# A change to a kernel

A Trainium2 kernel in Tile. Each change is traced through the code before it is run; then its result is given, and at the end why.

## The inputs

From the reference program:

~~~python
D_MODEL = 1024
BATCH = 1
SEQ = 1024
DEPTH = 1
HEAD_DIM = 64
ROPE_THETA = 10000.0
NORM_EPS = 1e-6
NEG_INF = -1e30
FORCE_SCORE = 1e9
DIFF_HEADS = 4
DIFF_VDIM = 2 * HEAD_DIM
DIFF_Q_BLOCK = 128
NSA_HEADS = 8
NSA_KV_GROUPS = 2
NSA_HPG = NSA_HEADS // NSA_KV_GROUPS
CMP_LEN = 32
CMP_STRIDE = 16
CMP_HIDDEN = 4 * HEAD_DIM
SEL_LEN = 64
SEL_TOPK = 16
WINDOW = 512
NSA_Q_BLOCK = 64
D_FF = int(math.ceil(8 * D_MODEL / 3 / 256)) * 256
DIFF_QK = DIFF_HEADS * 2 * HEAD_DIM
DIFF_V = DIFF_HEADS * DIFF_VDIM
NSA_Q = NSA_HEADS * HEAD_DIM
NSA_KV = NSA_KV_GROUPS * HEAD_DIM
NSA_GATES = 3 * NSA_HEADS
MERGE_GATES = 2 * D_MODEL
IN_SPLITS = (DIFF_QK, DIFF_QK, DIFF_V, NSA_Q, NSA_KV, NSA_KV, NSA_KV, NSA_KV, NSA_KV, NSA_KV, NSA_GATES, MERGE_GATES)
IN_DIM = sum(IN_SPLITS)
A_WIDTH = DIFF_V
B_WIDTH = NSA_HEADS * HEAD_DIM
kernel_name = "hybrid_diffattn_nsa_block"
_drawn_inputs = setup_inputs
def setup_inputs(seed: int = 0) -> dict:
    key = jax.random.key(seed)
    ks = jax.random.split(key, 22)
    def nrm(k, shape, scale):
        return jax.random.normal(k, shape, jnp.float32) * scale
    return {
        "x": nrm(ks[0], (BATCH, SEQ, D_MODEL), 1.0),
        "positions": jnp.tile(jnp.arange(SEQ, dtype=jnp.int32)[None, :], (BATCH, 1)),
        "attn_norm_g": 1.0 + nrm(ks[1], (DEPTH, D_MODEL), 0.02),
        "w_in": nrm(ks[2], (DEPTH, D_MODEL, IN_DIM), D_MODEL ** -0.5),
        "diff_lambda": nrm(ks[3], (DEPTH, 4, HEAD_DIM), 0.1),
        "diff_subln_g": 1.0 + nrm(ks[4], (DEPTH, DIFF_VDIM), 0.02),
        "cmp_pe_k": nrm(ks[5], (DEPTH, CMP_LEN, HEAD_DIM), 0.1),
        "cmp_pe_v": nrm(ks[6], (DEPTH, CMP_LEN, HEAD_DIM), 0.1),
        "cmp_k_w1": nrm(ks[7], (DEPTH, CMP_LEN * HEAD_DIM, CMP_HIDDEN), (CMP_LEN * HEAD_DIM) ** -0.5),
        "cmp_k_w2": nrm(ks[8], (DEPTH, CMP_HIDDEN, HEAD_DIM), CMP_HIDDEN ** -0.5),
        "cmp_v_w1": nrm(ks[9], (DEPTH, CMP_LEN * HEAD_DIM, CMP_HIDDEN), (CMP_LEN * HEAD_DIM) ** -0.5),
        "cmp_v_w2": nrm(ks[10], (DEPTH, CMP_HIDDEN, HEAD_DIM), CMP_HIDDEN ** -0.5),
        "w_branch_a": nrm(ks[11], (DEPTH, A_WIDTH, D_MODEL), A_WIDTH ** -0.5),
        "w_branch_b": nrm(ks[12], (DEPTH, B_WIDTH, D_MODEL), B_WIDTH ** -0.5),
        "w_out": nrm(ks[13], (DEPTH, D_MODEL, D_MODEL), D_MODEL ** -0.5),
        "ffn_norm_g": 1.0 + nrm(ks[14], (DEPTH, D_MODEL), 0.02),
        "w_gate": nrm(ks[15], (DEPTH, D_MODEL, D_FF), D_MODEL ** -0.5),
        "w_up": nrm(ks[16], (DEPTH, D_MODEL, D_FF), D_MODEL ** -0.5),
        "w_down": nrm(ks[17], (DEPTH, D_FF, D_MODEL), D_FF ** -0.5),
        "final_norm_g": 1.0 + nrm(ks[18], (D_MODEL,), 0.02),
    }
def setup_inputs(seed=0):
    import zlib
    import numpy as np
    out = dict(_drawn_inputs(seed))
    spreads = {}
    factors = {'attn_norm_g': 3.133,
     'diff_lambda': 8.0,
     'diff_subln_g': 6.299,
     'cmp_pe_k': 8.0,
     'cmp_pe_v': 3.65,
     'cmp_k_w1': 2.866,
     'cmp_k_w2': 2.907,
     'ffn_norm_g': 4.174,
     'final_norm_g': 2.9}
    for name, (base, spread) in spreads.items():
        noise = np.random.default_rng([zlib.crc32(name.encode()), seed]).standard_normal(out[name].shape)
        drawn = base * np.exp(spread * noise) if base else spread * noise
        out[name] = jnp.asarray(drawn.astype(out[name].dtype))
    for name, factor in factors.items():
        out[name] = (out[name] * factor).astype(out[name].dtype)
    return out
~~~

## The kernel

This version passes the check below. Parts that the changes do not touch are left out, as marked.

~~~python
import math
from contextlib import ExitStack
import concourse.bass as bass
import concourse.tile as tile
from concourse import mybir
from concourse._compat import with_exitstack
F32 = mybir.dt.float32
R = mybir.dt.float32r
I32 = mybir.dt.int32
BF = mybir.dt.bfloat16
AF = mybir.ActivationFunctionType
OP = mybir.AluOpType
AX = mybir.AxisListType.X
PSUM = bass.MemoryType.PSUM
S = 1024
OPTB = lambda br, j: False
SCA = lambda br, j: False
JORD = (3, 0, 2, 1)
MGF = lambda n, N: N * ((n + 1) / N) ** 1.0
TK = dict(schedule_with_timeline_sim=True)
D = 1024
NT = S // 128
KD = D // 128
HD = 64
DH = 4
NH = 8
NC = 63
DFF = 2816
NF = DFF // 128
EPS = 1e-6
BIG = 1e30
LAM_INIT = 0.8 - 0.6 * math.exp(-0.3 * 0)
QSCALE = -(HD ** -0.5)
COL_DQ, COL_DK, COL_DV, COL_NQ = 0, 512, 1024, 1536
COL_KC, COL_KS, COL_GATE, COL_MG = 2048, 2304, 2816, 2840
INV_FREQ = [1.0, 0.7498942017555237, 0.5623413324356079, 0.4216965138912201, 0.3162277638912201,
# ... lines 37 to 43 left out
def pieces(value, bits, n):
    out, rest = [], value
    for _ in range(n):
        e = math.floor(math.log2(rest)) - bits + 1
        p = math.floor(rest / 2.0 ** e) * 2.0 ** e
        out.append(p)
        rest -= p
    return out
def bcast_rows(ap, n, extra=()):
    return bass.AP(tensor=ap.tensor, offset=ap.offset, ap=[[0, 128], [1, n]])
@with_exitstack
def hybrid_block(ctx: ExitStack, tc: tile.TileContext, x, positions, attn_norm_g, w_in, diff_lambda,
                 diff_subln_g, cmp_pe_k, cmp_pe_v, cmp_k_w1, cmp_k_w2, cmp_v_w1, cmp_v_w2, w_branch_a,
                 w_branch_b, w_out, ffn_norm_g, w_gate, w_up, w_down, final_norm_g, out):
    nc = tc.nc
    V, A, G, T = nc.vector, nc.scalar, nc.gpsimd, nc.tensor
    x, out = x[0], out[0]
    w_in, w_branch_a, w_branch_b, w_out = w_in[0], w_branch_a[0], w_branch_b[0], w_out[0]
    w_gate, w_up, w_down = w_gate[0], w_up[0], w_down[0]
    mg_dram = [tc.dram_tile((128, S), F32, name="mgd%d" % i) for i in range(2 * KD)]
    ya_dram = [tc.dram_tile((128, S), F32, name="yad%d" % i) for i in range(DH)]
    def pool(name, bufs=1, **kw):
        return tc.tile_pool(name=name, bufs=bufs, reuse_waits="tile", **kw)
    const = ctx.enter_context(pool("const"))
    ident = const.tile([128, 128], F32, name="ident")
    G.memset(ident, 0.0)
    G.affine_select(ident, ident, pattern=[[-1, 128]], compare_op=OP.not_equal, fill=1.0, base=0,
                    channel_multiplier=1)
    causal = const.tile([128, 128], F32, name="causal")
    winmask = const.tile([128, 128], F32, name="winmask")
    G.memset(causal, 0.0)
    G.affine_select(causal, causal, pattern=[[-1, 128]], compare_op=OP.is_ge, fill=BIG, base=0,
                    channel_multiplier=1)
    G.memset(winmask, 0.0)
    G.affine_select(winmask, winmask, pattern=[[1, 128]], compare_op=OP.is_gt, fill=BIG, base=0,
                    channel_multiplier=-1)
    epst = const.tile([128, 1], F32, name="epst")
    V.memset(epst, EPS)
    identb = const.tile([128, 128], BF, name="identb")
    causalb = const.tile([128, 128], BF, name="causalb")
    winb = const.tile([128, 128], BF, name="winb")
    G.tensor_copy(identb, ident)
    G.tensor_copy(causalb, causal)
    G.tensor_copy(winb, winmask)
    def mm3(ps, pairs):
        n = len(pairs)
        for i, ((ah, al), (bh, bl)) in enumerate(pairs):
            T.matmul(ps, ah, bh, start=(i == 0), stop=False)
            T.matmul(ps, ah, bl, start=False, stop=False)
            last = T.matmul(ps, al, bh, start=False, stop=(i == n - 1))
        return last
    def rsqrt(pool, shape, ss, scale, name):
        a = pool.tile(shape, F32, name=name + "_a", bufs=2)
        r = pool.tile(shape, F32, name=name + "_r", bufs=2)
        t = pool.tile(shape, F32, name=name + "_t", bufs=2)
        A.activation(t, ss, AF.Sqrt, scale=scale, bias=epst)
        V.tensor_scalar(a, ss, scale, EPS, op0=OP.mult, op1=OP.add)
# ... lines 101 to 109 left out
    def norm_transpose(pool, psum, ptag, srcs, gain, dst_h, dst_l, tcol, eng=G, ubufs=2, ss=None):
        n = len(srcs)
        known = ss is not None
        if not known:
            ss = pool.tile([128, 2], F32, name="ss", bufs=2)[:, :n]
        sq = pool.tile([128, D], F32, name="sq", bufs=1) if eng is G else None
        us = [pool.tile([128, D], F32, name="u", bufs=ubufs) for _ in srcs]
        for i, src in enumerate(srcs):
            if eng is G:
                G.tensor_mul(us[i], src, gain)
            if not known:
                A.activation(sq if eng is G else us[i], src, AF.Square, accum_out=ss[:, i:i + 1])
        r = rsqrt(pool, [128, n], ss, 1.0 / D, "nrm%d" % n)
        for i, (src, u) in enumerate(zip(srcs, us)):
# ... lines 124 to 126 left out
            else:
                V.scalar_tensor_tensor(u, src, ri, gain, op0=OP.mult, op1=OP.mult)
            tp = psum.tile([128, KD, 128], F32, name=ptag, bufs=2)
            for k in range(KD):
                T.transpose(tp[:, k, :], u[:, k * 128:(k + 1) * 128], ident)
            hs = dst_h[:, :, tcol:tcol + 128]
            A.activation(hs, tp, AF.Copy)
            V.tensor_sub(dst_l[:, :, tcol:tcol + 128], tp, hs)
            tcol += 128
    att = ctx.enter_context(ExitStack())
    pst = att.enter_context(ExitStack())
    psum = pst.enter_context(pool("psumd", space=PSUM))
    early = ExitStack()
    ac = early.enter_context(pool("ac"))
    uh = ac.tile([128, KD, S], R, name="uh")
    ul = ac.tile([128, KD, S], R, name="ul")
    ropeC = ac.tile([128, NT, 2, HD], F32, name="ropeC")
    ropeS = ac.tile([128, NT, 2, HD], F32, name="ropeS")
    nlam = ac.tile([128, 1], F32, name="nlam")
    gsub = ac.tile([128, 128], F32, name="gsub")
    work = early.enter_context(pool("work", bufs=2))
    pcfg = {"tr": 1, "mm": 1}
    pst_last = [None]
    def tr_tile():
        return psum.tile([128, 4, 128], F32, name="tr", bufs=pcfg["tr"])
    def mm_tile(n):
        t = psum.tile([128, 512], F32, name="mm", bufs=pcfg["mm"])
        return t[:, :n]
    def s_tile():
        return psum.tile([128, 1024], F32, name="s", bufs=2)
    def chunks(w):
        return [(c, min(512, w - c)) for c in range(0, w, 512)]
    def load_weights(wp, parts, cap, rawbufs=1):
        width = sum(n for _, n in parts)
        whs, wls = [], []
        for k0 in range(0, KD, 2):
            if k0 % 4 == 0:
                raw = wp.tile([128, 4, cap], F32, name="pw_raw", bufs=rawbufs)[:, :, :width]
                c = 0
                for c0, n in parts:
                    nc.sync.dma_start(raw[:, :, c:c + n], w_in[k0 * 128:(k0 + 4) * 128, c0:c0 + n].rearrange(
                        "(k p) n -> p k n", p=128))
                    c += n
            rk = raw[:, k0 % 4:k0 % 4 + 2]
            wh = wp.tile([128, 2, cap], R, name="pw_h%d" % k0)[:, :, :width]
            wl = wp.tile([128, 2, cap], R, name="pw_l%d" % k0)[:, :, :width]
            V.tensor_copy(wh, rk)
            V.tensor_sub(wl, rk, wh)
            whs += [wh[:, 0], wh[:, 1]]
            wls += [wl[:, 0], wl[:, 1]]
        return whs, wls
    def project(w, tb, n):
        ps = mm_tile(n)
        ts = slice(tb * 128, (tb + 1) * 128)
        pst_last[0] = mm3(ps, [((uh[:, k, ts], ul[:, k, ts]), (w[0][k], w[1][k])) for k in range(KD)])
        return ps
    def rope_parts(ps, shape, C, Sn):
        n = math.prod(shape)
        v1 = work.tile([128, 256], F32, name="t1")[:, :n]
        v2 = work.tile([128, 256], F32, name="t2")[:, :n]
        if len(shape) == 3:
            v1, v2, pv = [v.rearrange("p (a b c) -> p a b c", a=shape[0], b=shape[1]) for v in (v1, v2, ps)]
        else:
            v1, v2, pv = [v.rearrange("p (a c) -> p a c", a=shape[0]) for v in (v1, v2, ps)]
        V.tensor_mul(v1, pv, C)
        V.tensor_mul(v2[..., 0:32], pv[..., 32:64], Sn[..., 0:32])
        V.tensor_mul(v2[..., 32:64], pv[..., 0:32], Sn[..., 32:64])
        return v1, v2
    def split_pair(dst, src, eng=V):
        hi = dst[..., 0, :]
        eng.tensor_copy(hi.bitcast(R), src)
        eng.tensor_sub(dst[..., 1, :], src, hi)
    def flat(ap):
        return ap.rearrange("p a b -> p (a b)")
    dwx = ExitStack()
    dw = dwx.enter_context(pool("dw"))
    def head_weights(h):
        return load_weights(dw, [(COL_DQ + h * 128, 128), (COL_DK + h * 128, 128), (COL_DV + h * 128, 128)], 384,
                            rawbufs=2)
    with pool("setup", side="right") as sp:
        posi = sp.tile([128, NT], I32, name="posi")
        nc.scalar.dma_start(posi, positions[0].rearrange("(t p) -> p t", p=128))
        xts = [sp.tile([128, D], F32, name="xt", bufs=4)]
        nc.sync.dma_start(xts[0], x[0:128, :])
        gB = sp.tile([128, D], F32, name="gB")
        nc.scalar.dma_start(gB, bcast_rows(attn_norm_g[0], D))
        warm = sp.tile([128, 1], F32, name="warm")
        V.memset(warm, 1.0)
        A.activation(warm, warm, AF.Sqrt)
        inv = sp.tile([128, 32], F32, name="inv")
        for i, f in enumerate(INV_FREQ):
            G.memset(inv[:, i:i + 1], f)
        pos = sp.tile([128, NT], F32, name="pos")
        V.tensor_copy(pos, posi)
        sh = [128, NT, 32]
        ang = sp.tile(sh, F32, name="ang")
        kk = sp.tile(sh, F32, name="kk")
        kb = sp.tile(sh, F32, name="kb")
        magic = 1.5 * 2.0 ** 23
        def cycles(dst, src):
            V.tensor_scalar(dst, src, 1.0 / (2.0 * math.pi), magic, op0=OP.mult, op1=OP.add)
            V.tensor_scalar(dst, dst, magic, None, op0=OP.subtract)
        def rope_angles():
# ... lines 230 to 251 left out
        for tbs in ((0,), (1,), (2, 3), (4, 5), (6, 7)):
            for tb in tbs:
                if tb > 0:
                    xts.append(sp.tile([128, D], F32, name="xt", bufs=4))
                    nc.sync.dma_start(xts[tb], x[tb * 128:(tb + 1) * 128, :])
            if tbs[0] == 1:
                w0 = head_weights(0)
            norm_transpose(sp, psum, "s", [xts[tb] for tb in tbs], gB, uh, ul, tbs[0] * 128,
                           V if tbs[0] < 2 else G, ubufs=3)
            if tbs[0] == 1:
                rope_angles()
    with pool("da", bufs=2) as da, pool("mgp") as mgp:
        st = {}
        def d_project(n):
            h, i = divmod(n, NT)
            if i == 0:
                st["w"] = w0 if h == 0 else head_weights(h)
                st["kT", h] = da.tile([128, 2, S], R, name="kT")
                st["vv", h] = da.tile([128, NT, 2, 128], R, name="vv")
# ... lines 271 to 274 left out
            t1, t2 = rope_parts(ps[:, :256], (2, 2, HD), ropeC[:, i, :, None, :].to_broadcast(shp),
                                ropeS[:, i, :, None, :].to_broadcast(shp))
            A.activation(vv[:, i, 0], ps[:, 256:384], AF.Copy)
            V.tensor_sub(vv[:, i, 1], ps[:, 256:384], vv[:, i, 0])
            qd = da.tile([128, 2, 2, HD], F32, name="qd")
            for d_ in range(2):
                G.tensor_add(qd[:, :, d_], t1[:, 0], t2[:, 0])
            kf = da.tile([128, 2, HD], F32, name="kf")
            G.tensor_add(kf, t1[:, 1], t2[:, 1])
            ks = da.tile([128, 2, 2, HD], F32, name="ks")
            split_pair(ks, kf, G)
            st["qk", n] = (qd, ks)
        def d_transpose(n):
# ... lines 288 to 293 left out
            qh = da.tile([128, 2, 128], R, name="qh")
            ql = da.tile([128, 2, 128], R, name="ql")
# ... lines 296 to 299 left out
        def d_scores(n):
            h, i = divmod(n, NT)
            W = (i + 1) * 128
            qh, ql = st.pop(("q", n))
            kT = st["kT", h]
            mn = da.tile([128, 2], F32, name="mn")
            sm = da.tile([128, 2], F32, name="sm")
            rc = da.tile([128, 2], F32, name="rc")
            p0 = da.tile([128, S], F32, name="p0")[:, :W]
# ... lines 309 to 325 left out
        def d_values(n):
            h, i = divmod(n, NT)
            p0 = st.pop(("p", n))
            if i == 0:
                st["y", h] = (da.tile([128, NT, 128], F32, name="yraw"), da.tile([128, NT], F32, name="yss"))
            yraw, yss = st["y", h]
            o = psum.tile([128, 256], F32, name="o", bufs=1)
            parts = []
            for b0 in range(0, i + 1, 4):
# ... lines 335 to 338 left out
                ah = da.tile([128, 4, 128], R, name="ah")
                al = da.tile([128, 4, 128], R, name="al")
# ... lines 341 to 348 left out
            ot = da.tile([128, 128], F32, name="ot")
# ... lines 350 to 352 left out
        def d_norm(h):
            yraw, yss = st.pop(("y", h))
            rs = rsqrt(da, [128, NT], yss, 1.0 / 128, "sub")
            V.tensor_scalar(rs, rs, 1.0 - LAM_INIT, None, op0=OP.mult)
            for i in range(NT):
                V.scalar_tensor_tensor(yraw[:, i], yraw[:, i], rs[:, i:i + 1], gsub, op0=OP.mult, op1=OP.mult)
            nc.gpsimd.dma_start(ya_dram[h], flat(yraw))
        def lam_scalar():
            lam = da.tile([128, 4, HD], F32, name="lam", bufs=1)
            nc.gpsimd.dma_start(flat(lam), bcast_rows(diff_lambda[0], 4 * HD))
            nc.gpsimd.dma_start(gsub, bcast_rows(diff_subln_g[0], 128))
            lp = da.tile([128, 2, HD], F32, name="lp", bufs=1)
            ls = da.tile([128, 2], F32, name="ls", bufs=1)
            V.tensor_mul(lp, lam[:, 0:4:2, :], lam[:, 1:4:2, :])
            V.tensor_reduce(ls, lp, op=OP.add, axis=AX)
            A.activation(ls, ls, AF.Exp)
            V.tensor_sub(nlam, ls[:, 1:2], ls[:, 0:1])
            V.tensor_scalar(nlam, nlam, -LAM_INIT, None, op0=OP.add)
        def merge_unit(u):
            blk, half = divmod(u, 2)
            if half == 0:
                raw = mgp.tile([128, KD, 128], F32, name="mg_raw")
                wh = mgp.tile([128, KD, 128], R, name="mg_h", bufs=2)
                wl = mgp.tile([128, KD, 128], R, name="mg_l", bufs=2)
                c0 = COL_MG + blk * 128
                nc.sync.dma_start(raw, w_in[:, c0:c0 + 128].rearrange("(k p) n -> p k n", p=128))
                V.tensor_copy(wh, raw)
                V.tensor_sub(wl, raw, wh)
                st["mg"] = (wh, wl)
            wh, wl = st["mg"]
            hs = slice(half * 512, half * 512 + 512)
            with tc.issue_after(st["last"].ins):
                ps = psum.tile([128, 512], F32, name="mg", bufs=1)
                mm3(ps, [((wh[:, k], wl[:, k]), (uh[:, k, hs], ul[:, k, hs])) for k in range(KD)])
            mst = mgp.tile([128, 512], F32, name="mg_st", bufs=2)
            A.activation(mst, ps, AF.Copy)
            nc.gpsimd.dma_start(mg_dram[blk][:, hs], mst)
        N = DH * NT
        mg_done = [0]
        def mg_target(n):
            return int(MGF(n, N) + 1e-6)
        for n in range(-2, N):
# ... lines 395 to 404 left out
            if n >= 0:
                while mg_done[0] < mg_target(n):
                    merge_unit(mg_done[0])
                    mg_done[0] += 1
                if n >= NT and n % NT == 0:
                    d_norm(n // NT - 1)
        d_norm(DH - 1)
    dwx.close()
    pst.close()
    pst = att.enter_context(ExitStack())
    psum = pst.enter_context(pool("psumk", space=PSUM))
    pcfg.update(tr=3, mm=5)
    nks = att.enter_context(pool("nks", side="right"))
    gates = nks.tile([128, NT, 24], F32, name="gates")
    kC = nks.tile([128, 2, 2, HD], R, name="kC")
    vC = nks.tile([128, 2, 2, 128], R, name="vC")
    cmask = nks.tile([128, NT, HD], BF, name="cmask")
    nka = att.enter_context(pool("nka", side="right"))
    kNs, vNs = [], []
    def kv_tiles(pl, j):
        vNs.append(pl.tile([128, NT, 2, 2, HD], R, name="vN%d" % j))
        kNs.append(pl.tile([128, 2, 2, S], R, name="kN%d" % j))
# ... lines 427 to 432 left out
    pe = cp.tile([128, 2, 2, HD], F32, name="pe")
    for j, src in enumerate((cmp_pe_k, cmp_pe_v)):
        for var in range(2):
            nc.gpsimd.dma_start(pe[:, j, var, :], bass.AP(
                tensor=src.tensor, offset=src.offset + var * 16 * HD, ap=[[0, 8], [HD, 16], [1, HD]]))
    cm32 = cp.tile([128, NT, HD], F32, name="cm32")
    G.memset(cm32, 0.0)
    G.affine_select(cm32, cm32, pattern=[[128, NT], [-16, HD]], compare_op=OP.is_ge, fill=BIG, base=-31,
                    channel_multiplier=1)
    G.tensor_copy(cmask, cm32)
    xC = cp.tile([128, 2, 2, 2, 2, S // 2], R, name="xC")
    def pipelined(first, second, items, lag=1):
        buf = []
        for it in items:
            buf.append((it, first(it)))
            if len(buf) > lag:
                second(*buf.pop(0))
        for b in buf:
            second(*b)
    kst = {}
    def k_project(it):
# ... lines 454 to 458 left out
        ps = project(kst["w"], tb, 280 if kind == "c" else 256)
        sh = [128, 2, HD]
        if kind == "q":
# ... lines 462 to 464 left out
            qf = work2.tile([128, 4, HD], F32, name="xf")
            G.tensor_add(qf, t1, t2)
            qs = work2.tile([128, 4, 2, HD], F32, name="xs", bufs=4)
# ... lines 468 to 472 left out
        if kind == "kv":
            kd = work2.tile([128, 2, 2, HD], F32, name="xc")
            for d_ in range(2):
                G.tensor_add(kd[:, :, d_], t1, t2)
            vN = vNs[j]
            A.activation(vN[:, tb, :, 0], pv, AF.Copy)
            V.tensor_sub(vN[:, tb, :, 1], pv, vN[:, tb, :, 0])
            return kd
        A.activation(gates[:, tb], ps[:, 256:280], AF.Copy)
        xc = work2.tile([128, 2, 2, HD], F32, name="xc")
        G.tensor_add(xc[:, 0], t1, t2)
        A.activation(xc[:, 1], pv, AF.Copy)
        out_ = []
        for jj in range(2):
            xs = work2.tile([128, 2, 2, 2, HD], F32, name="xs", bufs=4)
# ... lines 488 to 494 left out
    def k_transpose(it, data):
        kind, j, tb = it
        ts = slice(tb * 128, (tb + 1) * 128)
        if kind == "q":
            tp = tr_tile()
            for b in range(4):
                T.transpose(tp[:, b], flat(data[:, b]), ident)
            A.activation(qN[:, j * 4:j * 4 + 4, ts], tp, AF.Copy)
        elif kind == "kv":
            tp = tr_tile()
            for g in range(2):
                T.transpose(tp[:, g], flat(data[:, g]), ident)
            kN = kNs[j]
            A.activation(kN[:, 0, :, ts], tp[:, 0:2], AF.Copy)
            V.tensor_sub(kN[:, 1, :, ts], tp[:, 0:2], kN[:, 0, :, ts])
        else:
            for jj in range(2):
                tp = tr_tile()
                for g in range(2):
                    for var in range(2):
                        T.transpose(tp[:, g * 2 + var], flat(data[jj][:, g, var]), ident)
                hs_ = slice(tb * 64, tb * 64 + 64)
                for par in range(2):
                    rows = slice(par * 64, par * 64 + 64)
                    hi = xC[rows, 0, jj, :, :, hs_].rearrange("p v g t -> p g v t")
                    src = tp[rows, :, par::2].rearrange("p (g v) t -> p g v t", g=2)
                    A.activation(hi, src, AF.Copy)
                    V.tensor_sub(xC[rows, 1, jj, :, :, hs_].rearrange("p v g t -> p g v t"), src, hi)
    pipelined(k_project, k_transpose, [("c", 0, tb) for tb in range(NT)] + [("kv", 0, tb) for tb in range(NT)])
    for j, (w1, w2) in enumerate(((cmp_k_w1, cmp_k_w2), (cmp_v_w1, cmp_v_w2))):
        hc = mm_tile(256)[:127]
        w1v = w1[0].rearrange("(m p) n -> p m n", p=128)
        w2s = cp.tile([128, 2, 2, HD], F32, name="w2s")
        for r in range(2):
            nc.gpsimd.dma_start(w2s[:, :, r], w2[0].rearrange("(f p) n -> p f n", p=128))
        for mc in range(0, 16, 4):
            raw = cp.tile([128, 4, 256], F32, name="w1_raw", bufs=2)
            wh = cp.tile([128, 4, 256], R, name="w1_h", bufs=2)
            wl = cp.tile([128, 4, 256], R, name="w1_l", bufs=2)
            nc.sync.dma_start(raw, w1v[:, mc:mc + 4, :])
            A.activation(wh, raw, AF.Copy)
            V.tensor_sub(wl, raw, wh)
            for b in range(4):
                m = mc + b
                sv = [flat(xC[:, v, j, m // 8])[:, m % 8 + (m // 8) * 8:m % 8 + (m // 8) * 8 + 8 * 126 + 1:8]
                      for v in range(2)]
                T.matmul(hc, sv[0], wh[:, b], start=(m == 0), stop=False)
                T.matmul(hc, sv[0], wl[:, b], start=False, stop=False)
                T.matmul(hc, sv[1], wh[:, b], start=False, stop=(m == 15))
        hs = cp.tile([128, 256], F32, name="hs")
        A.activation(hs[:127], hc, AF.Silu)
        hT = cp.tile([128, 2, 128], F32, name="hT")
        tp = tr_tile()
        for f in range(2):
            T.transpose(tp[:, f, :127], hs[:127, f * 128:(f + 1) * 128], ident[:127, :127])
        V.memset(hT, 0.0)
        V.tensor_copy(hT[:, :, 0:63], tp[:, 0:2, 0:63])
# ... lines 552 to 559 left out
        else:
            V.memset(vC.bitcast(F32), 0.0)
            hd = cp.tile([128, 2, 2, HD], F32, name="hd")
            for g in range(2):
# ... lines 564 to 568 left out
                for par in range(2):
                    rows = slice(par * 64, par * 64 + 64)
                    V.tensor_copy(vC[rows, g, par, 0:64], vp[rows])
                    V.tensor_sub(vC[rows, g, par, 64:128], vp[rows], vC[rows, g, par, 0:64])
    cpx.close()
    nkb = att.enter_context(pool("nkb", side="right"))
    kv_tiles(nkb, 1)
    qN = nkb.tile([128, NH, S], R, name="qN")
    pipelined(k_project, k_transpose, [("kv", 1, tb) for tb in range(NT)] +
              [("q", hq, tb) for hq in range(2) for tb in range(NT)])
    A.activation(gates, gates, AF.Sigmoid)
    early.close()
    pst.close()
    psum = att.enter_context(pool("psumn", space=PSUM))
    pcfg.update(tr=3, mm=1)
    ybp = ctx.enter_context(ExitStack())
    ybT = ybp.enter_context(pool("yb")).tile([128, NH // 2, S], F32, name="ybT")
    yap = ybp.enter_context(pool("ya"))
    ya = [yap.tile([128, DH, S], R, name="ya%d" % i) for i in range(2)]
    def ya_transpose(h):
        yr = yap.tile([128, NT, 128], F32, name="yr")
        nc.sync.dma_start(flat(yr), ya_dram[h])
        for i0 in (0, 4):
            tp = tr_tile()
            for b in range(4):
                T.transpose(tp[:, b], yr[:, i0 + b], ident)
            dst = [y[:, h, i0 * 128:i0 * 128 + 512] for y in ya]
            A.activation(dst[0], flat(tp), AF.Copy)
            V.tensor_sub(dst[1], flat(tp), dst[0])
    with pool("na", bufs=2) as na:
        nst = {}
        sh8 = [128, NH, HD]
        def n_cmp(j):
            for a in range(2):
                i = 2 * j + a
                ts = slice(i * 128, (i + 1) * 128)
                cs = s_tile()[:, :512]
                T.matmul(cs, identb, cmask[:, i:i + 1, :].to_broadcast(sh8), start=True, stop=False)
                for h in range(NH):
                    for v in range(2):
                        T.matmul(cs[:, h * 64:h * 64 + 64], qN[:, h, ts], kC[:, v, h // 4], start=False,
                                 stop=(h == NH - 1 and v == 1))
                cs = cs.rearrange("p (a b) -> p a b", a=NH)
                pc = na.tile(sh8, F32, name="pc", bufs=8)
                cst = na.tile([128, NH], F32, name="cst")
                V.tensor_reduce(cst, cs, op=OP.min, axis=AX)
                V.tensor_sub(pc, cs, cst[:, :, None].to_broadcast(sh8))
                A.activation(pc, pc, AF.Exp, scale=-1.0)
                V.tensor_reduce(cst, pc, op=OP.add, axis=AX)
                V.reciprocal(cst, cst)
                V.tensor_mul(cst, cst, gates[:, i, 0:8])
                if i == 0:
                    G.affine_select(cst, cst, pattern=[[0, NH]], compare_op=OP.is_ge, fill=0.0, base=-31,
                                    channel_multiplier=1)
                G.tensor_mul(pc, pc, cst[:, :, None].to_broadcast(sh8))
                nst["pc", j, a] = pc
        def n_scores(u):
            j, h, br = u
            g = h // 4
            pb = []
            sm = na.tile([128, 2], F32, name="sm", bufs=4)
            for a in range(2):
                i = 2 * j + a
                k0 = 0 if br == 0 else max(0, i - 4)
                W = (i + 1 - k0) * 128
                s_ = s_tile()
                qv = qN[:, h, i * 128:(i + 1) * 128]
                for c0, n in chunks(W):
                    for v in range(2):
                        if v == 1:
                            if c0 + n == W:
                                T.matmul(s_[:, W - 128:W], identb, causalb, start=False, stop=False)
                            if c0 == 0 and br == 1 and i >= 4:
                                T.matmul(s_[:, 0:128], identb, winb, start=False, stop=False)
                        T.matmul(s_[:, c0:c0 + n], qv, kNs[br][:, v, g, k0 * 128 + c0:k0 * 128 + c0 + n],
                                 start=(v == 0), stop=(v == 1))
                mn = na.tile([128, 1], F32, name="mn", bufs=4)
                V.tensor_reduce(mn, s_[:, :W], op=OP.min, axis=AX)
                p = na.tile([128, S if br == 0 else 640], F32, name="p%d" % br, bufs=3)[:, :W]
                A.activation(p, s_[:, :W], AF.Exp, bias=mn, scale=-1.0, accum_out=sm[:, a:a + 1])
                pb.append((p, k0))
            V.reciprocal(sm, sm)
            V.tensor_mul(sm, sm, gates[:, 2 * j:2 * j + 2, (br + 1) * 8 + h])
            for a in range(2):
                p = pb[a][0]
                if SCA(br, j):
                    A.activation(p, p, AF.Copy, scale=sm[:, a:a + 1])
                else:
                    G.tensor_mul(p, p, sm[:, a:a + 1].to_broadcast([128, p.shape[1]]))
            nst["p", u] = pb
        def n_values(u):
            j, h, br = u
            g = h // 4
            i0, i1 = 2 * j, 2 * j + 1
            pb = nst.pop(("p", u))
            if br == 0:
                total = 2 * (1 + (i1 + 1) + (i1 - max(0, i0 - 4) + 1))
                nst["o"] = [mm_tile(256), 0, total]
                if h % 2 == 0:
                    tp = tr_tile()
                    for a in range(2):
                        T.transpose(tp[:, a], flat(nst["pc", j, a][:, h:h + 2]), ident)
                    ch = na.tile([128, 2, 128], R, name="ch")
                    cl = na.tile([128, 2, 128], R, name="cl")
                    A.activation(ch, tp[:, 0:2], AF.Copy)
                    V.tensor_sub(cl, tp[:, 0:2], ch)
                    nst["c"] = (ch, cl)
            ost = nst["o"]
            def av(lhsT, rhs, q0, q1):
                o, done, total = ost
                T.matmul(o[:, q0:q1], lhsT, rhs, start=(done == 0), stop=(done == total - 1))
                ost[1] += 1
            def flush():
                if "todo" in nst:
                    nst.pop("todo")()
            def after_cmp(h=h, g=g, c=nst["c"]):
                for t in c:
                    av(vC[:, g, h % 2], flat(t), 0, 256)
            for b0 in range(pb[0][1], i1 + 1, 4):
                nb = min(4, i1 + 1 - b0)
                ph = na.tile([128, 4, 2, 128], R, name="ph", bufs=2)
                pl = na.tile([128, 4, 2, 128], R, name="pl", bufs=2)
                for a, i in enumerate((i0, i1)):
# ... lines 692 to 696 left out
                    for b in bs:
                        T.transpose(tp[:, b - b0], p[:, (b - k0) * 128:(b - k0 + 1) * 128], ident)
                    sl = slice(bs[0] - b0, bs[-1] - b0 + 1)
                    if OPTB(br, j):
                        pf = na.tile([128, 4, 128], F32, name="pf", bufs=3)
                        A.activation(pf[:, sl], tp[:, sl], AF.Copy)
                        V.tensor_copy(ph[:, sl, a], pf[:, sl])
                        G.tensor_sub(pl[:, sl, a], pf[:, sl], ph[:, sl, a])
                    else:
                        A.activation(ph[:, sl, a], tp[:, sl], AF.Copy)
                        V.tensor_sub(pl[:, sl, a], tp[:, sl], ph[:, sl, a])
                flush()
                if br == 0 and b0 == 0:
                    after_cmp()
                def go(b0=b0, nb=nb, ph=ph, pl=pl):
                    for b in range(b0, b0 + nb):
                        q0 = 0 if b <= i0 else 128
                        q1 = 256 if b >= pb[1][1] else 128
                        for pt in (ph, pl):
                            av(flat(vNs[br][:, b, g]), flat(pt[:, b - b0])[:, q0:q1], q0, q1)
                nst["todo"] = go
            if br == 1:
                def fin(o=ost[0], go=nst["todo"]):
                    go()
                    assert ost[1] == ost[2]
                    r0 = (h % 2) * 64
                    ot = na.tile([64, 256], F32, name="ot")
                    A.activation(ot, o[64:128], AF.Copy)
                    V.tensor_add(ybT[r0:r0 + 64, h // 2, i0 * 128:i0 * 128 + 256], o[0:64], ot)
                nst["todo"] = fin
        blocks = [(hp, j) for hp in range(NH // 2) for j in JORD]
        units = [(j, 2 * hp + e, br) for hp, j in blocks for e in range(2) for br in range(2)]
        n_cmp(JORD[0])
        n_scores(units[0])
        for n, u in enumerate(units):
            if n + 1 < len(units):
                n_scores(units[n + 1])
            n_values(u)
            blk, r = divmod(n, 4)
            if r == 1 and blk + 1 < len(JORD):
                nst.pop("todo")()
                n_cmp(JORD[blk + 1])
            if r == 1 and blk in (5, 7, 9, 11):
                ya_transpose((blk - 5) // 2)
        if "todo" in nst:
            nst.pop("todo")()
    att.close()
    mres = ctx.enter_context(ExitStack())
    mT = mres.enter_context(pool("mT", side="right")).tile([128, 2, KD, S], R, name="mT")
    wop = mres.enter_context(pool("wo", side="right"))
    NW = 256
    def load_wo(ch):
        whs, wls = [], []
        for k0 in range(0, KD, 2):
            if k0 % 4 == 0:
                raw = wop.tile([128, 4, NW], F32, name="wo_raw")
                nc.sync.dma_start(raw, w_out[k0 * 128:(k0 + 4) * 128, ch * NW:(ch + 1) * NW].rearrange(
                    "(k p) n -> p k n", p=128))
            rk = raw[:, k0 % 4:k0 % 4 + 2]
            wh = wop.tile([128, 2, NW], R, name="wo_h%d" % k0)
            wl = wop.tile([128, 2, NW], R, name="wo_l%d" % k0)
            V.tensor_copy(wh, rk)
            V.tensor_sub(wl, rk, wh)
            whs += [wh[:, 0], wh[:, 1]]
            wls += [wl[:, 0], wl[:, 1]]
        return whs, wls
    def load_ffn_weights(pl, nm, src, f, bufs):
        raw = pl.tile([128, KD, 128], F32, name=nm + "r", bufs=1)
        nc.sync.dma_start(raw, src[:, f * 128:(f + 1) * 128].rearrange("(k p) n -> p k n", p=128))
        wh = pl.tile([128, KD, 128], R, name=nm + "h", bufs=bufs)
        wl = pl.tile([128, KD, 128], R, name=nm + "l", bufs=bufs)
        V.tensor_copy(wh, raw)
        V.tensor_sub(wl, raw, wh)
        return wh, wl
    with pool("br") as br, pool("brp", space=PSUM) as bp:
        yb = [br.tile([128, NH // 2, S], R, name="yb%d" % i) for i in range(2)]
        for hp in range(NH // 2):
            V.tensor_copy(yb[0][:, hp], ybT[:, hp])
            V.tensor_sub(yb[1][:, hp], ybT[:, hp], yb[0][:, hp])
        for dm in range(KD):
            ws = []
            for nm, src in (("wa", w_branch_a), ("wb", w_branch_b)):
                raw = br.tile([128, 4, 128], F32, name=nm + "_r", bufs=1)
                nc.sync.dma_start(raw, src[:, dm * 128:(dm + 1) * 128].rearrange("(k p) n -> p k n", p=128))
                wh = br.tile([128, 4, 128], R, name=nm + "_h", bufs=2)
                wl = br.tile([128, 4, 128], R, name=nm + "_l", bufs=2)
                V.tensor_copy(wh, raw)
                V.tensor_sub(wl, raw, wh)
                ws.append((wh, wl))
            sg = br.tile([128, 2, S], F32, name="sg", bufs=2)
            for b in range(2):
                nc.sync.dma_start(sg[:, b], mg_dram[b * KD + dm])
            A.activation(sg, sg, AF.Sigmoid)
            for half in range(2):
                hs = slice(half * 512, half * 512 + 512)
                for b, yy in enumerate((ya, yb)):
                    ps = bp.tile([128, 512], F32, name="br", bufs=4)
                    mm3(ps, [((ws[b][0][:, k], ws[b][1][:, k]), (yy[0][:, k, hs], yy[1][:, k, hs]))
                             for k in range(4)])
                    V.tensor_mul(sg[:, b, hs], sg[:, b, hs], ps)
                V.tensor_add(sg[:, 0, hs], sg[:, 0, hs], sg[:, 1, hs])
                V.tensor_copy(mT[:, 0, dm, hs], sg[:, 0, hs])
                V.tensor_sub(mT[:, 1, dm, hs], sg[:, 0, hs], mT[:, 0, dm, hs])
        wo = load_wo(0)
    ybp.close()
    hres = ctx.enter_context(pool("hres"))
    hx = hres.tile([128, NT, D], F32, name="hx")
    u2 = hres.tile([128, 2, KD, S], R, name="u2")
    ff0 = ctx.enter_context(pool("ff0"))
    wg0 = load_ffn_weights(ff0, "w0", w_gate, 0, 1)
    with pool("op") as op, pool("opp", space=PSUM) as pp:
        gF = op.tile([128, D], F32, name="gF")
        nc.sync.dma_start(gF, bcast_rows(ffn_norm_g[0], D))
        for tb in range(NT):
            nc.sync.dma_start(hx[:, tb], x[tb * 128:(tb + 1) * 128, :])
        junk = op.tile([128, NW], F32, name="junk")
        ssp = op.tile([128, NT, D // NW], F32, name="ssp")
        sst = op.tile([128, NT], F32, name="sst")
        for ch in range(D // NW):
            if ch > 0:
                wo = load_wo(ch)
            for tb in range(NT):
                ts = slice(tb * 128, (tb + 1) * 128)
                ps = pp.tile([128, 512], F32, name="wo", bufs=4)[:, :NW]
                mm3(ps, [((mT[:, 0, k, ts], mT[:, 1, k, ts]), (wo[0][k], wo[1][k])) for k in range(KD)])
                hsl = hx[:, tb, ch * NW:(ch + 1) * NW]
                V.tensor_add(hsl, hsl, ps)
# ... lines 824 to 829 left out
    with pool("ff") as ff, pool("ffp", space=PSUM) as fp:
        gO = ff.tile([128, D], F32, name="gO")
        nc.sync.dma_start(gO, bcast_rows(final_norm_g, D))
        def gate_up(f):
            cs = slice(f * 128, (f + 1) * 128)
            ws = []
            ws.append(wg0 if f == 0 else load_ffn_weights(ff, "wg", w_gate, f, 2))
            ws.append(load_ffn_weights(ff, "wu", w_up, f, 2))
            raw = ff.tile([128, D], F32, name="wdr", bufs=1)
            nc.sync.dma_start(raw, w_down[cs, :])
            dh = ff.tile([128, D], R, name="wdh", bufs=2)
            dl = ff.tile([128, D], R, name="wdl", bufs=2)
            V.tensor_copy(dh, raw)
            V.tensor_sub(dl, raw, dh)
            hh = ff.tile([128, S], R, name="hh", bufs=2)
            hl = ff.tile([128, S], R, name="hl", bufs=2)
            for half in range(2):
                hs = slice(half * 512, half * 512 + 512)
                pgu = []
                for b in range(2):
                    ps = fp.tile([128, 512], F32, name="gu%d" % b, bufs=2)
                    wh, wl = ws[b]
                    mm3(ps, [((wh[:, k], wl[:, k]), (u2[:, 0, k, hs], u2[:, 1, k, hs])) for k in range(KD)])
                    pgu.append(ps)
                sl = ff.tile([128, 512], F32, name="sl", bufs=2)
                A.activation(sl, pgu[0], AF.Silu)
                V.tensor_mul(sl, sl, pgu[1])
                V.tensor_copy(hh[:, hs], sl)
                V.tensor_sub(hl[:, hs], sl, hh[:, hs])
            return hh, hl, dh, dl
        def down(sts, last):
            for tb in range(NT):
                ts = slice(tb * 128, (tb + 1) * 128)
                for c in range(2):
                    cs = slice(c * 512, c * 512 + 512)
                    ps = fp.tile([128, 512], F32, name="dn", bufs=4)
                    mm3(ps, [((hh[:, ts], hl[:, ts]), (dh[:, cs], dl[:, cs])) for hh, hl, dh, dl in sts])
                    V.tensor_add(hx[:, tb, cs], hx[:, tb, cs], ps)
                if last:
                    sq = ff.tile([128, D], F32, name="sq", bufs=1)
                    y = ff.tile([128, D], F32, name="y", bufs=2)
                    ss = ff.tile([128, 1], F32, name="ss", bufs=2)
                    A.activation(sq, hx[:, tb], AF.Square, accum_out=ss)
                    r = rsqrt(ff, [128, 1], ss, 1.0 / D, "fin")
                    if tb in (0, 2, 4):
                        G.tensor_mul(y, hx[:, tb], gO)
                        A.activation(y, y, AF.Copy, scale=r)
                    else:
                        V.scalar_tensor_tensor(y, hx[:, tb], r, gO, op0=OP.mult, op1=OP.mult)
                    nc.sync.dma_start(out[ts, :], y)
        sts = []
        for f in range(NF):
# ... lines 882 to 885 left out
_INS = ["x", "positions", "attn_norm_g", "w_in", "diff_lambda", "diff_subln_g", "cmp_pe_k", "cmp_pe_v",
        "cmp_k_w1", "cmp_k_w2", "cmp_v_w1", "cmp_v_w2", "w_branch_a", "w_branch_b", "w_out", "ffn_norm_g",
        "w_gate", "w_up", "w_down", "final_norm_g"]
def kernel(**inputs):
# ... lines 890 to 894 left out
    for name in _INS:
        a = np.ascontiguousarray(inputs[name])
        arrays[f"in_{name}_dram"] = a
        args.append(nc.dram_tensor(f"in_{name}_dram", a.shape, mybir.dt.from_np(a.dtype),
                                   kind="ExternalInput").ap())
    args.append(nc.dram_tensor("out_0_dram", (1, S, D), F32, kind="ExternalOutput").ap())
# ... lines 901 to 905 left out
~~~

## The check

Each version is built for the chip and then run in the instruction-level simulator with its race detector on. The run must end, and the outputs must be finite and agree with the reference within bounds. A version can fail by a data race, a semaphore race, a deadlock, NaN or inf, wrong values, a read of memory that it has not written, or a refusal by the build. The simulator fills memory that was never written with NaN and refuses most reads of bytes that still belong to an earlier tile. Tile gives a tile its slot at its first write; tiles of one tag take their slots in the order in which the code first writes them, while other ready work may be reordered; a deadlock over slots is found when the kernel is built. The race detector takes semaphore waits and drains, with what follows from them, as order. Queue order serves between TensorE's matmuls and transposes, except in the row-tile case below; on another engine it does not order a compute instruction's write after an earlier compute instruction's read, whatever the distance. It also counts as data races, when nothing orders them, two engines on one PSUM bank and 32-partition quadrant, reads included; two matmuls from different row tiles of one tiling mode into one bank and quadrant; and two Pool instructions in which different Q7 cores both read or both write the same 16 partitions, the cores being counted from each operand's start partition. A wait on an engine's compute instruction covers its earlier compute instructions. Most reads of SBUF or PSUM bytes last written under another tensor's name are refused, padding included.

## Change 1, to the kernel above

~~~diff
--- before.py
+++ after.py
@@ -61,6 +61,7 @@
     w_in, w_branch_a, w_branch_b, w_out = w_in[0], w_branch_a[0], w_branch_b[0], w_out[0]
     w_gate, w_up, w_down = w_gate[0], w_up[0], w_down[0]
     mg_dram = [tc.dram_tile((128, S), F32, name="mgd%d" % i) for i in range(2 * KD)]
+    ba_dram = [tc.dram_tile((128, S), F32, name="bad%d" % i) for i in range(KD)]
     ya_dram = [tc.dram_tile((128, S), F32, name="yad%d" % i) for i in range(DH)]
     def pool(name, bufs=1, **kw):
         return tc.tile_pool(name=name, bufs=bufs, reuse_waits="tile", **kw)
@@ -580,7 +581,7 @@
     early.close()
     pst.close()
     psum = att.enter_context(pool("psumn", space=PSUM))
-    pcfg.update(tr=3, mm=1)
+    pcfg.update(tr=2, mm=1)
     ybp = ctx.enter_context(ExitStack())
     ybT = ybp.enter_context(pool("yb")).tile([128, NH // 2, S], F32, name="ybT")
     yap = ybp.enter_context(pool("ya"))
@@ -596,6 +597,23 @@
             A.activation(dst[0], flat(tp), AF.Copy)
             V.tensor_sub(dst[1], flat(tp), dst[0])
     with pool("na", bufs=2) as na:
+        def branch_a(u):
+            dm, half = divmod(u, 2)
+            if half == 0:
+                raw = na.tile([128, DH, 128], F32, name="wa_r", bufs=1)
+                wh = na.tile([128, DH, 128], R, name="wa_h", bufs=2)
+                wl = na.tile([128, DH, 128], R, name="wa_l", bufs=2)
+                nc.sync.dma_start(raw, w_branch_a[:, dm * 128:(dm + 1) * 128].rearrange("(k p) n -> p k n", p=128))
+                V.tensor_copy(wh, raw)
+                V.tensor_sub(wl, raw, wh)
+                nst["wa"] = (wh, wl)
+            wh, wl = nst["wa"]
+            hs = slice(half * 512, half * 512 + 512)
+            ps = psum.tile([128, 512], F32, name="bat", bufs=1)
+            mm3(ps, [((wh[:, k], wl[:, k]), (ya[0][:, k, hs], ya[1][:, k, hs])) for k in range(DH)])
+            bst = na.tile([128, 512], F32, name="ba_st", bufs=1)
+            A.activation(bst, ps, AF.Copy)
+            nc.gpsimd.dma_start(ba_dram[dm][:, hs], bst)
         nst = {}
         sh8 = [128, NH, HD]
         def n_cmp(j):
@@ -609,7 +627,7 @@
                         T.matmul(cs[:, h * 64:h * 64 + 64], qN[:, h, ts], kC[:, v, h // 4], start=False,
                                  stop=(h == NH - 1 and v == 1))
                 cs = cs.rearrange("p (a b) -> p a b", a=NH)
-                pc = na.tile(sh8, F32, name="pc", bufs=8)
+                pc = na.tile(sh8, F32, name="pc", bufs=2)
                 cst = na.tile([128, NH], F32, name="cst")
                 V.tensor_reduce(cst, cs, op=OP.min, axis=AX)
                 V.tensor_sub(pc, cs, cst[:, :, None].to_broadcast(sh8))
@@ -724,20 +742,24 @@
                     A.activation(ot, o[64:128], AF.Copy)
                     V.tensor_add(ybT[r0:r0 + 64, h // 2, i0 * 128:i0 * 128 + 256], o[0:64], ot)
                 nst["todo"] = fin
-        blocks = [(hp, j) for hp in range(NH // 2) for j in JORD]
+        blocks = [(hp, j) for j in range(NT // 2) for hp in range(NH // 2)]
         units = [(j, 2 * hp + e, br) for hp, j in blocks for e in range(2) for br in range(2)]
-        n_cmp(JORD[0])
+        n_cmp(0)
         n_scores(units[0])
         for n, u in enumerate(units):
             if n + 1 < len(units):
                 n_scores(units[n + 1])
             n_values(u)
             blk, r = divmod(n, 4)
-            if r == 1 and blk + 1 < len(JORD):
+            if r == 1 and blk % 4 == 3 and blk < 12:
                 nst.pop("todo")()
-                n_cmp(JORD[blk + 1])
-            if r == 1 and blk in (5, 7, 9, 11):
-                ya_transpose((blk - 5) // 2)
+                n_cmp(blk // 4 + 1)
+            if n < 4:
+                ya_transpose(n)
+            if r == 3 and blk >= 1:
+                branch_a(blk - 1)
+                if blk == 15:
+                    branch_a(15)
         if "todo" in nst:
             nst.pop("todo")()
     att.close()
@@ -775,7 +797,7 @@
             V.tensor_sub(yb[1][:, hp], ybT[:, hp], yb[0][:, hp])
         for dm in range(KD):
             ws = []
-            for nm, src in (("wa", w_branch_a), ("wb", w_branch_b)):
+            for nm, src in (("wb", w_branch_b),):
                 raw = br.tile([128, 4, 128], F32, name=nm + "_r", bufs=1)
                 nc.sync.dma_start(raw, src[:, dm * 128:(dm + 1) * 128].rearrange("(k p) n -> p k n", p=128))
                 wh = br.tile([128, 4, 128], R, name=nm + "_h", bufs=2)
@@ -786,12 +808,15 @@
             sg = br.tile([128, 2, S], F32, name="sg", bufs=2)
             for b in range(2):
                 nc.sync.dma_start(sg[:, b], mg_dram[b * KD + dm])
+            bat = br.tile([128, S], F32, name="bat", bufs=2)
+            nc.sync.dma_start(bat, ba_dram[dm])
             A.activation(sg, sg, AF.Sigmoid)
+            G.tensor_mul(sg[:, 0], sg[:, 0], bat)
             for half in range(2):
                 hs = slice(half * 512, half * 512 + 512)
-                for b, yy in enumerate((ya, yb)):
+                for b, yy in ((1, yb),):
                     ps = bp.tile([128, 512], F32, name="br", bufs=4)
-                    mm3(ps, [((ws[b][0][:, k], ws[b][1][:, k]), (yy[0][:, k, hs], yy[1][:, k, hs]))
+                    mm3(ps, [((ws[0][0][:, k], ws[0][1][:, k]), (yy[0][:, k, hs], yy[1][:, k, hs]))
                              for k in range(4)])
                     V.tensor_mul(sg[:, b, hs], sg[:, b, hs], ps)
                 V.tensor_add(sg[:, 0, hs], sg[:, 0, hs], sg[:, 1, hs])
~~~

### Trace

1. The diff, hunk by hunk:
 - `ba_dram`: eight new DRAM tiles (128, 1024) F32, names `bad0` to `bad7`.
 - `pcfg.update(tr=2, mm=1)`: PSUM tag `tr` goes from 3 slots to 2 in `psumn`.
 - `branch_a(u)`: new SBUF tags `wa_r`, `wa_h`, `wa_l`, `ba_st` in `na`, PSUM tag `bat`; reads `ya`, writes `ba_dram`.
 - `pc`: bufs 8 to 2.
 - Unit order: `j` outer (0..3), `hp` inner; `n_cmp(j+1)` at r == 1 of blocks 3, 7, 11; `ya_transpose(n)` for n < 4; `branch_a` at r == 3.
 - Final branch stage: only `wb` is loaded, new SBUF tag `bat`, a Pool multiply into `sg[:, 0]`, one matmul group per half.

2. PSUM space in `psumn`. `tr` is 4*128*4 = 2048 bytes, one bank, times 2. `mm` is one bank. `s` is 4096 bytes, two banks, times 2 = 4. `bat` is 512*4 = 2048 bytes, one bank. The sum is 2 + 1 + 4 + 1 = 8, the eight banks that the Trainium skill's PSUM page gives. It fits exactly, and `bat` shares no bank with `o`.

3. SBUF in `na`. `pc` is 8*64*4 = 2 KiB, so six slots fewer return 12 KiB. New: `wa_r` 2 KiB, `wa_h` 2*2, `wa_l` 2*2, `ba_st` 2, together 12 KiB. Growth is zero. In `br`, the old `wa_r`, `wa_h`, `wa_l` gave back 10 KiB and `bat` takes 2*4 = 8 KiB.

4. Do two `pc` slots suffice? `n_cmp(0)` writes `pc` for a = 0 and 1. The readers are `T.transpose(tp[:, a], flat(nst["pc", j, a][:, h:h + 2]), ident)`, run when `br == 0` and `h % 2 == 0`, which is r == 0 of each block.
 - j = 0: readers at n = 0, 4, 8, 12 (h = 0, 2, 4, 6). `n_cmp(1)` is emitted at n = 13 (blk 3, r 1), after the reader at 12.
 - j = 1: `n_cmp(2)` at n = 29, last reader at 28.
 - j = 2: `n_cmp(3)` at n = 45, last reader at 44; j = 3 is read at 48 to 60.
 Each third write of the tag follows all readers of the tile it evicts, and none of those readers needs the new tile. The key is also set before use: n = 16 reads `nst["pc", 1, a]`, set at 13. At n = 14 (h = 7) the even-h branch is skipped and `nst["c"]` from n = 12 serves. Closed, with neither a cycle nor a stale read.

5. The deferred `todo`. At r == 1 the unit has br == 1, so `nst["todo"] = fin` was just set and `nst.pop("todo")()` finds it. The next `flush` tests `if "todo" in nst`, so an empty key is harmless. `fin` asserts `ost[1] == ost[2]`. For j = 0, total = 2*(1 + 2 + 2) = 10; `av` runs 2 for the compressed part, 4 for br 0 and 4 for br 1, which is 10. For j = 3 (i0 = 6, i1 = 7): total = 2*(1 + 8 + 6) = 30, and 2 + 16 + 12 = 30. The reorder keeps (h, br) pairs adjacent, so `nst["o"]` is never replaced between a head's two units.

6. The single `mm` slot. `mm_tile(256)` is called at br == 0, but its first write is in `after_cmp`, after `flush()` has run the previous `fin`, which reads `o[64:128]` and `o[0:64]`. The old `o` is thus released by instructions emitted before the new first matmul.

7. Can `tr=2` starve? Each `tr` tile is filled by transposes, then read by an ACT copy and a Vector subtract emitted right after (lines 692 to 696 are left out, but the printed readers are inside the same iteration). No deferred closure holds a `tr` tile: `go` uses `ph`, `pl` and `vNs`, and `after_cmp` uses `ch`, `cl`. Two slots only reduce overlap.

8. `ya` before `branch_a`. `ya_transpose(n)` for n = 0..3 covers h = 0..3, with two 512-column halves each, so both `ya` tiles are wholly written by n = 3. Its source `ya_dram[h]` is written by `d_norm(h)`, the last being `d_norm(DH - 1)`, long before. `yr` has one slot; its second load waits for the transposes of the first, which depend on nothing later. `branch_a(0)` comes at n = 7, and Tile sees `ya` as a tile dependency.

9. Coverage of `branch_a`. blk = 1 gives u = 0, blk 8 gives u = 7, blk 15 gives u = 14 and then 15. With `divmod(u, 2)`, u = 0..15 gives every dm 0..7 and both halves. The even u loads `nst["wa"]`, and the following u reuses it with no even u in between. `nst` is bound after the definition of `branch_a` but before its first call. The key `"wa"` collides with no other key.

10. Operands in `branch_a`. `w_branch_a` is 512 rows, `(k p)` with k = 4, matching `raw` [128, 4, 128]. The split goes to `R` tiles; `ya` is `R`; output is [128, 512] F32, one bank. `mm3` starts with `start=(i == 0)` and ends k = 3. Its bank contains nothing else, so clearing that bank's bits cannot disturb the pending `o` group at r == 3. The ACT copy reads PSUM, which ACT may do; the DMA reads SBUF `bst`, not PSUM. `ba_st` with one slot makes the next copy wait for the DMA's completion; for its data, that DMA waits only on the preceding copy. No ring of waits arises.

11. DRAM hand-over. Two `nc.gpsimd` DMAs write halves of `ba_dram[dm]`; `nc.sync.dma_start(bat, ba_dram[dm])` reads all 1024 columns. The Trainium skill's DMA page says that DMAs are ordered only by completion semaphores. `ba_dram` comes from `tc.dram_tile`, like `mg_dram`, so Tile tracks the access and generates that wait. All bytes are written first, by step 9.

12. The `sg` chain. DMAs fill `sg`; `A.activation(sg, sg, AF.Sigmoid)`; then `G.tensor_mul(sg[:, 0], sg[:, 0], bat)`. All three operands are SBUF, F32, [128, 1024], starting at partition 0, so each Q7 core touches its own partitions and Pool avoids PSUM. The Vector product goes to `sg[:, 1, hs]`, disjoint, and `V.tensor_add(sg[:, 0, hs], ...)` crosses engines and gets a wait from Tile. The values are sigmoid(gate a)*branch a + sigmoid(gate b)*branch b, as before; the extra F32 copies lose nothing of the PSUM sum.

13. Indices in the final stage. `ws` has one element, and `ws[0]` holds the `wb` pair; `for b, yy in ((1, yb),)` keeps column 1 of `sg`. Tag `bat` here belongs to pool `br`, apart from the PSUM tag.

14. Weighing. The riskiest new accesses are the evicting `pc` writes in `n_cmp(j+1)`, closed by `if r == 1 and blk % 4 == 3 and blk < 12`, and the `ba_dram` read, closed by the tracked DRAM tile. No fault was found; the forecast is that the version passes.

Verdict before the run: it passes the check (chance of passing: 94 in 100).

### Result

The version passed the check.

## Why change 1 passed

A near version read memory that it had not written, or went out of bounds:

~~~text
RuntimeError: Attempt to read data for sbuf tensor ya0_6887 (id: 943) accessed memory that's potentially conflicting with
  - uh_117 (line 142, id: 13)
~~~

From that version to this one:

~~~diff
--- before.py
+++ after.py
@@ -755,8 +755,10 @@
                 nst.pop("todo")()
                 n_cmp(blk // 4 + 1)
-            if n < 8 and n % 2 == 1:
-                ya_transpose(n // 2)
-            if r == 3:
-                branch_a(blk)
+            if n < 4:
+                ya_transpose(n)
+            if r == 3 and blk >= 1:
+                branch_a(blk - 1)
+                if blk == 15:
+                    branch_a(15)
         if "todo" in nst:
             nst.pop("todo")()
~~~

The weakest point is the first `branch_a`. One call contracts over all four heads: `for k in range(DH)` reads `ya[0][:, k, hs]` and `ya[1][:, k, hs]`, while `ya_transpose(h)` fills one head only.

The passing loop runs `ya_transpose(n)` under `if n < 4`, so heads 0 to 3 are written at n = 0, 1, 2, 3. `if r == 3 and blk >= 1` puts `branch_a(0)` at n = 7, after every writer in code order, so each matmul read has an earlier write to depend on. The shifted index still covers u = 0 to 15, because block 15 calls 14 and then 15.

The near version transposed at n = 1, 3, 5, 7 and called `branch_a(blk)` at r == 3. Its `branch_a(0)` therefore came at n = 3, with heads 0 and 1 written and heads 2 and 3 due only at n = 5 and 7. A read has no dependency on a write issued later. The message fits: `ya0` was read where the bytes still belonged to `uh`, whose pool `early.close()` had ended. The message does not name the head; k = 2, the first unwritten one, is likely.

The deciding rule, stated by the check and seen in the message, refuses most reads of bytes that still belong to an earlier tile.

On a chip. No chip run of this version is shown, and a pass in the simulator leaves that open.

The trace in hindsight. The forecast was right. Step 8 decided it: "both `ya` tiles are wholly written by n = 3", with `branch_a(0)` at n = 7. The code gives the same numbers, and step 9's count of u = 0 to 15 holds too.

Recounted: PSUM is 2 + 1 + 4 + 1 = 8 banks; `na` returns 12 KiB and takes 12 KiB; the third `pc` writes at n = 13, 29, 45 follow the last readers at 12, 28, 44.

Step 14 ranked `pc` and `ba_dram` as the riskiest accesses and left out `ya`, where the near version broke. Step 7 rested partly on left-out lines about the `tr` tile. The pass settles its doubt about slots, and that of step 4, for the build.

To carry over. When a contraction over several heads is moved into the loop whose iterations fill those heads, find the trip of its first call and check that every head it reads is written earlier in code order, not just the first ones.
